# A change to a kernel

A Trainium2 kernel in Tile. Each change is traced through the code before it is run; then its result is given, and at the end why.

## The inputs

From the reference program:

~~~python
D_MODEL = 1024
BATCH = 1
SEQ = 256
DEPTH = 4
N_MIXERS = 3
D_FF = 2816
EPS = 1e-6
GDN_HEADS = 8
GDN_DK = 128
GDN_DV = 128
GDN_CONV = 4
GDN_CHUNK = 64
SC_WIDTH = 3
NSA_HEADS = 16
NSA_KV_HEADS = 4
NSA_GROUP = NSA_HEADS // NSA_KV_HEADS
NSA_DH = 64
CMP_BLOCK = 32
CMP_STRIDE = 16
CMP_HIDDEN = 256
SLC_BLOCK = 64
SLC_TOPK = 16
N_LOCAL = 2
WINDOW = 512
NSA_Q_BLOCK = 32
ROPE_THETA = 10000.0
NEG = -1e30
FORCE = 1e9
N_GDN = (DEPTH + 2) // 3
N_SC = (DEPTH + 1) // 3
N_NSA = DEPTH // 3
kernel_name = "hybrid_gdn_shortconv_nsa_macaron"
~~~

The reference program's inputs, by name, type and shape:

~~~text
x: float32 [1, 256, 1024]
positions: int32 [1, 256]
ffn_norm: float32 [4, 2, 1024]
ffn_w_gate_up: float32 [4, 2, 1024, 5632]
ffn_w_down: float32 [4, 2, 2816, 1024]
mixer_norm: float32 [4, 1024]
gdn_w_in: float32 [2, 1024, 4112]
gdn_conv_w: float32 [2, 4, 3072]
gdn_A_log: float32 [2, 8]
gdn_dt_bias: float32 [2, 8]
gdn_out_norm: float32 [2, 128]
gdn_w_out: float32 [2, 1024, 1024]
sc_w_in: float32 [1, 1024, 3072]
sc_conv_w: float32 [1, 3, 1024]
sc_w_out: float32 [1, 1024, 1024]
nsa_w_in: float32 [1, 1024, 2608]
nsa_q_norm: float32 [1, 64]
nsa_k_norm: float32 [1, 3, 64]
nsa_cmp_pe: float32 [1, 2, 32, 64]
nsa_cmp_w1: float32 [1, 2, 2048, 256]
nsa_cmp_b1: float32 [1, 2, 256]
nsa_cmp_w2: float32 [1, 2, 256, 64]
nsa_cmp_b2: float32 [1, 2, 64]
nsa_w_out: float32 [1, 1024, 1024]
~~~

## The kernel

This version passes the check below. Parts that the changes do not touch are left out, as marked.

~~~python
from contextlib import ExitStack
import concourse.bass as bass
import concourse.tile as tile
from concourse import mybir
from concourse._compat import with_exitstack
F32 = mybir.dt.float32
F32R = mybir.dt.float32r
BF16 = mybir.dt.bfloat16
I32 = mybir.dt.int32
AF = mybir.ActivationFunctionType
OP = mybir.AluOpType
AX = mybir.AxisListType
D = 1024
S = 256
DFF = 2816
KT = D // 128
FT = DFF // 128
EPS = 1e-6
ROPE_THETA = 10000.0
PI, TWO_PI = 3.1415925, 6.283185307179586
# ... lines 21 to 26 stand in the diff
        self.nc = tc.nc
        self.raw_pool = ctx.enter_context(tc.tile_pool(name="raw", bufs=self.LOADS))
        self.part_pool = ctx.enter_context(tc.tile_pool(name="parts", bufs=self.ROOM))
        self.srcs, self.halves, self.last, self.kept = [], [], {}, set()
        self.raw, self.parts = {}, {}
        self.loaded = self.high = self.low = self.retired = self.freed = 0
    def add(self, srcs, halves):
        first, piece = len(self.srcs), len(self.halves) // 2
        self.srcs += srcs
        for n, view in halves:
            self.last[first + n] = len(self.halves)
            self.halves.append((first + n, view))
        return list(range(piece, len(self.halves) // 2))
    def keep(self, srcs):
        first = len(self.srcs)
        self.srcs += srcs
        self.kept.update(range(first, len(self.srcs)))
        return list(range(first, len(self.srcs)))
    def plain(self, c):
        return self.raw[c]
    def release(self, c):
        self.kept.remove(c)
        self.last[c] = -1
        self.free()
    def free(self):
        while self.freed < self.loaded and self.freed not in self.kept and self.last[self.freed] < self.low:
# ... lines 53 to 55 left out
    def view(t, dims):
# ... lines 57 to 60 left out
        return t[:, :n].rearrange(f"p ({' '.join(names)}) -> p {' '.join(names)}", **dict(zip(names, dims)))
    def load(self):
        while self.loaded < min(self.freed + self.LOADS, len(self.srcs)):
            src = self.srcs[self.loaded]
            raw = self.view(self.raw_pool.tile([128, 2048], F32, name="raw"), src.shape[1:])
# ... lines 66 to 81 left out
        raw = self.half(g)
# ... lines 83 to 93 left out
    def ahead(self, i, engine=None):
        while self.high < min(2 * i + 2, len(self.halves), self.retired + self.ROOM):
# ... lines 96 to 100 left out
        while self.low < self.high:
# ... lines 102 to 112 left out
def kernel_body(ctx, tc, plan, a, out):
    nc = tc.nc
    ctx.enter_context(tc.manual_schedule())
    const = ctx.enter_context(tc.tile_pool(name="const", bufs=1))
    big = ctx.enter_context(tc.tile_pool(name="big", bufs=1))
    work = ctx.enter_context(tc.tile_pool(name="work", bufs=2))
    psum = ctx.enter_context(tc.tile_pool(name="psum", bufs=1, space=bass.MemoryType.PSUM))
    W = Weights(tc, ctx)
    def bank(tag="acc"):
        return psum.tile([128, 512], F32, name=tag, tag=tag, bufs=4)
    def mid():
        return bank("mid")
    def b8(dt, name, shape=(KT, S)):
        return big.tile([128, *shape], dt, name=name, tag="b8", bufs=10)
    def t2(name, shape=(2, S), dt=F32):
        return work.tile([128, *shape], dt, name=name, tag="t2", bufs=8)
    def add_pairs(w):
        w = w.rearrange("(k p) (t n) -> p k t n", p=128, t=2)
        ids = []
        for c in range(0, w.shape[3], 256):
            ids += W.add([w[:, h:h + 4, :, c:c + 256] for h in (0, 4)],
                         [(h, lambda r, s=s: r[:, :, :, s * 128:(s + 1) * 128]) for s in range(2) for h in range(2)])
        return ids
    def add_rows(w, rows):
        w = w.rearrange("(k p) n -> p k n", p=128)
        ids = []
        for c in range(0, rows // 128, 2):
            ids += W.add([w[:, c:c + 2]], [(0, lambda r, s=s: r[:, s:s + 1]) for s in range(2)])
        return ids
    def add_cols(w, c0, n):
        w = w.rearrange("(k p) n -> p k n", p=128)
        ids = []
        for c in range(c0, c0 + n, 512):
            ids += W.add([w[:, h:h + 4, c:c + 512] for h in (0, 4)],
                         [(h, lambda r, s=s: r[:, :, s * 256:(s + 1) * 256]) for s in range(2) for h in range(2)])
        return ids
    def add_wide(w, c):
        w = w.rearrange("(k p) n -> p k n", p=128)
        return W.add([w[:, h:h + 4, c:c + 512] for h in (0, 4)],
                     [(h, lambda r, s=s: r[:, 2 * s:2 * s + 2]) for h in range(2) for s in range(2)])
    steps = []
    for kind, layer, i in plan:
        if kind == "ffn":
# ... lines 156 to 164 stand in the diff
            steps.append((add_wide(w, 1536), add_wide(w, 2048), add_wide(w, 0), add_cols(w, 1024, 512),
                          add_wide(w, 512), W.keep([w1[0, 0], w1[0, 1]]), W.keep([w1[1, 0], w1[1, 1]]),
                          add_rows(a["nsa_w_out"][i], D)))
        if kind == "sc":
            w = a["sc_w_in"][i]
            steps.append((add_pairs(w[:, D:]), add_cols(w, 0, D), add_rows(a["sc_w_out"][i], D)))
    xin = b8(F32, "xin", (2, D))
    norm_rows = t2("norm_rows", (128,))[:96]
    nc.sync.dma_start(norm_rows[:64], a["ffn_norm"].rearrange("l i (k p) -> (l i k) p", p=128))
    nc.scalar.dma_start(norm_rows[64:], a["mixer_norm"].rearrange("l (k p) -> (l k) p", p=128))
    for c in range(0, D, 512):
        nc.sync.dma_start(xin[:, :, c:c + 512], a["x"][0, :, c:c + 512].rearrange("(t p) d -> p t d", p=128))
    W.load()
    ij = const.tile([128, 128], I32, name="ij")
    nc.gpsimd.iota(ij, pattern=[[1, 128]], base=0, channel_multiplier=-1)
    ident = const.tile([128, 128], F32, name="ident")
    nc.vector.tensor_scalar(ident, ij, 0.0, None, op0=OP.is_equal)
    ones = const.tile([128, 128], F32, name="ones")
    nc.vector.memset(ones, 1.0)
    neghalf = const.tile([128, 16], F32, name="neghalf")
    nc.vector.memset(neghalf, -0.5)
    def busy(times):
        p = mid()
        for _ in range(times):
            nc.tensor.matmul(p[:, :128], ones, ident, start=True, stop=True)
    x = const.tile([128, KT, S], F32, name="x")
# ... lines 191 to 197 left out
    def norm_start():
        n = Normed()
        n.hi, n.lo = b8(F32R, "xhi"), b8(F32R, "xlo")
        n.sq = b8(F32, "sq")
# ... lines 202 to 216 left out
    def norm_sums(n):
# ... lines 218 to 220 left out
        n.r = work.tile([128, 2], F32, name="rcol")
        nc.vector.tensor_scalar(n.r, p[:, :2], 1.0 / D, EPS, op0=OP.mult, op1=OP.add)
        nc.gpsimd.tensor_tensor(n.r, n.r, neghalf[:, :2], op=OP.pow)
    def norm_rows(n):
# ... lines 225 to 227 left out
        p = bank()[:, :S]
        nc.tensor.matmul(p, ones, dg, start=True, stop=True)
        W.lo()
        n.rb = work.tile([128, S], F32, name="rb")
# ... lines 232 to 238 left out
    def rest(steps):
        while True:
            try:
                next(steps)
# ... lines 243 to 253 left out
    def add_rows_steps(pieces, inputs, ktiles, scale, next_col, engine=None):
        outs = [pair("mid") for _ in range(4)]
        nn = None
        for q, j in enumerate(pieces):
            last = q == len(pieces) - 1
# ... lines 259 to 261 left out
            for kk, m in ([(kk, m) for m in range(0, KT, 2) for kk in range(2)] if last else
# ... lines 263 to 265 left out
                for s in range(2):
                    sl = slice((m + s) * 128, (m + s + 1) * 128)
                    mm3(outs[m // 2][:, s], (hi[:, sl], lo[:, sl]), inputs(k), k == 0 and s == 0, k == ktiles - 1)
                if last and kk == 1:
                    nc.vector.scalar_tensor_tensor(x[:, m:m + 2], outs[m // 2], scale, x[:, m:m + 2],
# ... lines 271 to 313 left out
    def dense(j, n):
        acc = pair()
# ... lines 316 to 320 left out
    def two_first(pieces, n):
        accs = [dense(pieces[0], n), pair()]
        W.use(pieces[1])
        for k in range(KT):
# ... lines 325 to 328 left out
            if k == 5:
                norm_rows(n)
                W.ahead(pieces[0] + 3)
            two_cols(pieces[1], accs[1], [k], n)
        W.retire(pieces[1])
        W.ahead(pieces[1] + 3)
        return accs
    def ffn(pieces, n, next_col, loads):
        gu, dn = pieces
        hh, hl = [], []
        def tail(m, acc):
# ... lines 340 to 350 left out
            if m % 8 == 0:
                hh.append(b8(F32R, "hhi"))
                hl.append(b8(F32R, "hlo"))
# ... lines 354 to 357 left out
        accs = two_first(gu, n)
        for m in range(2):
            tail(m, accs[m])
        for m in range(2, FT):
            acc = dense(gu[m], n)
# ... lines 363 to 373 left out
    def sc(pieces, n, next_col):
        cx, bs, outs = pieces
        sc_consts()
        y = b8(F32, "sc_y")
        zh, zl = b8(F32R, "sc_zh"), b8(F32R, "sc_zl")
        def tail(m, acc, rb2):
# ... lines 380 to 388 left out
            for j in (1, 2):
                w = sc_taps[:, (2 - j) * 8 + m:(2 - j) * 8 + m + 1]
                nc.vector.scalar_tensor_tensor(yc[:, j:], c[:, :S - j], w, yc[:, j:], op0=OP.mult, op1=OP.add)
            W.lo()
            nc.gpsimd.tensor_mul(y[:, m], yc, n.rb)
        accs = two_first(cx, n)
        rb2 = work.tile([128, S], F32, name="rb2", bufs=1)
        nc.vector.tensor_mul(rb2, n.rb, n.rb)
        for m in range(2):
            tail(m, accs[m], rb2)
        for m in range(2, KT):
            tail(m, dense(cx[m], n), rb2)
        for m in range(0, KT, 2):
            acc = dense(bs[m // 2], n)
# ... lines 403 to 410 left out
        return add_rows_out(outs, lambda k: (zh[:, k], zl[:, k]), KT, 1.0, next_col)
# ... lines 412 to 414 left out
    dram = ctx.enter_context(tc.tile_pool(name="dram", bufs=1, space=bass.MemoryType.DRAM))
    def small(name, shape, dt=F32):
        return work.tile([128, *shape], dt, name=name, bufs=1)
    def gdn_masks():
# ... lines 419 to 444 left out
        if not hasattr(G, "identb"):
# ... lines 446 to 450 left out
    def gdn_loads(g, i):
# ... lines 452 to 454 left out
        nc.gpsimd.dma_start(wab, a["gdn_w_in"][i, :, 4 * D:].rearrange("(k p) n -> p k n", p=128))
        g.rows = small("adt", (2, 8))
        for t, x in enumerate(("gdn_A_log", "gdn_dt_bias")):
            src = a[x][i]
            nc.gpsimd.dma_start(g.rows[:, t], bass.AP(tensor=src.tensor, offset=src.offset, ap=[[0, 128], [1, 8]]))
        g.on = small("onorm", (1,))
        nc.gpsimd.dma_start(g.on, a["gdn_out_norm"][i].rearrange("(p o) -> p o", o=1))
        yield
        if not hasattr(G, "tri"):
# ... lines 464 to 472 left out
    def gdn_decays(g, n):
        p = mid()[:16, :S]
        for k in range(KT):
            mm3(p, [v[:, k] for v in g.ab], (n.hi[:, k], n.lo[:, k]), k == 0, k == KT - 1)
        c = t2("abrows", (S,))[:16]
# ... lines 478 to 498 left out
        s, s2, q = small("gs", (2, 8)), small("gs2", (2, 8)), small("gq", (2, 8))
# ... lines 500 to 527 left out
    def tiles(j, n, engine=None, other=None):
        acc = pair()
        W.use(j)
        for k in range(KT):
            if k:
                yield
            two_cols(j, acc, [k], n)
            converted(k, engine, other)
        W.retire(j)
        return [acc]
    class Dense:
        def __init__(self, work):
            self.tails, self.done = [], 0
            self.steps, self.finished = self.run(work), False
        def run(self, work):
            for products, tail in work:
                acc = yield from products
                self.tails.append(tail(acc))
                yield
            self.finished = True
        def pump(self):
            self.tails = [t for t in self.tails if next(t, self) is not self]
        def fill(self, steps):
            for _ in range(steps):
                next(self.steps, None)
                self.done += 1
                self.pump()
        def until(self, step):
            self.fill(max(0, step - self.done))
        def meet(self, condition):
            while not condition():
                self.fill(1)
        def products(self):
            for _ in self.steps:
                self.done += 1
                self.pump()
    def l2(name, shape=(2, S), dt=F32):
        return work.tile([128, *shape], dt, name=name, tag="l2", bufs=5)
    def wait(steps):
        for _ in range(steps):
# ... lines 568 to 573 stand in the diff
    LK = 20
# ... lines 575 to 580 stand in the diff
    LE = 0
    LF = 5
    C1 = 2
    C2 = 6
    C3 = 1
    def conv(t, taps, tiles, o):
        for s, m in enumerate(tiles):
            nc.scalar.activation(o[:, s], t[:, s], AF.Copy, scale=taps[:, 72 + m:73 + m])
        yield from wait(C1)
        for s, m in enumerate(tiles):
            for j in (1, 2, 3):
                c = (3 - j) * 24 + m
                nc.vector.scalar_tensor_tensor(o[:, s, j:], t[:, s, :S - j], taps[:, c:c + 1], o[:, s, j:],
                                               op0=OP.mult, op1=OP.add)
        yield from wait(C2)
# ... lines 596 to 602 stand in the diff
        iv, ivt = b8(F32, "giv", (16, 128)), b8(F32, "givt", (16, 128))
        for half in range(2):
            h = Gdn()
            h.keys = h.roots = h.values = 0
            h.ga = b8(F32, "ga", (4, 2, 2, 128))
            k = b8(F32, "gk", (4, 4, 128))
            h.k2 = k[:, :2]
            h.kd, h.kE, h.qd = (k[:, q] for q in range(3))
            h.iv, h.ivt = iv[:, 8 * half:8 * half + 8], ivt[:, 8 * half:8 * half + 8]
            h.K, h.sv = [None, None], sv[:, half]
            h.gates = [k[:, 3]]
            H.append(h)
        def scaled(acc):
            while not hasattr(n, "rb"):
                yield
            t = t2("g_t")
            nc.vector.tensor_mul(t, acc, n.rb[:, None, :].to_broadcast([128, 2, S]))
            yield
            return t
        def two_heads():
            return mid().rearrange("p (x t c) -> p x t c", x=2, t=2)
        def turned(x):
            p = two_heads()
            for e in range(2):
                for t in range(2):
                    nc.tensor.transpose(p[:, e, t], x[:, e, t * 128:(t + 1) * 128], ident)
            return p
        def products(k, x):
            p = two_heads()
            for e in range(2):
                for t in range(2):
                    c = slice(t * 128, (t + 1) * 128)
# ... lines 635 to 641 left out
        def decayed(p):
# ... lines 643 to 657 left out
            done.add(("decays", p))
            yield
        def keys_in(p, acc):
# ... lines 661 to 664 left out
            while "steps" not in done:
                yield
            yield from conv(t, g.taps, (8 + 2 * p, 9 + 2 * p), k)
            nc.scalar.activation(t, k, AF.Tanh, scale=0.5)
            yield from wait(C3)
            nc.vector.scalar_tensor_tensor(k, t, 1.0, k, op0=OP.add, op1=OP.mult)
            yield from wait(LT)
            while ("decays", p) not in done:
                yield
            pk = turned(k)
            pa = products(k, k)
            yield from wait(LP)
            nc.vector.tensor_mul(f.ga[:, e:e + 2, :, 1], pa, f.ga[:, e:e + 2, :, 0])
            squares(pk, q, e, 1)
            nc.scalar.activation(f.k2[:, :, e:e + 2], pk.rearrange("p x t c -> p t x c"), AF.Copy)
            m = n2[:, q, e:e + 2].rearrange("p h t -> p (h t)")
            nc.vector.tensor_scalar(m, ss[:, q, e:e + 2, :, 1].rearrange("p h t -> p (h t)"), 4 * EPS, None, op0=OP.add)
            f.keys += 2
            yield from wait(LS)
            nc.gpsimd.tensor_tensor(f.sv[:, 2 * e:2 * e + 4], m, G.half[:, :4], op=OP.pow)
            f.roots += 2
            yield from wait(LK)
            for x in range(2):
                h = 2 * p + x
                nc.scalar.activation(f.kd[:, e + x], f.kd[:, e + x], AF.Copy, scale=g.ekd[:, h:h + 1])
                nc.scalar.activation(f.kE[:, e + x], f.kE[:, e + x], AF.Copy, scale=g.egc[:, h:h + 1])
        def queries_in(p, acc):
# ... lines 692 to 698 stand in the diff
            while ("decays", 3) not in done:
                yield
            nc.scalar.activation(o, o, AF.Silu)
            yield from wait(LQ)
            pk = turned(o)
            pa = products(f.K[p % 2], o)
            nc.gpsimd.tensor_mul(f.qd[:, e:e + 2], o[:, :, 128:], f.qd[:, e:e + 2])
            yield
# ... lines 707 to 715 stand in the diff
                yield
# ... lines 717 to 726 stand in the diff
                    c = 2 * (e + x) + t
                    nc.scalar.activation(f.v[:, c], pv[:, x, t], AF.Copy, scale=f.sv[:, c:c + 1])
# ... lines 729 to 736 stand in the diff
                yield
# ... lines 738 to 744 stand in the diff
                while h.keys < 4:
                    yield
                nc.vector.reciprocal(d[:, q], n2[:, q])
                nc.vector.tensor_mul(d[:, q], d[:, q], g.beta[:, :, 4 * q:4 * q + 4].rearrange("p t h -> p h t"))
                h.D = d[:, q].rearrange("p h t -> p (h t)")
                nc.vector.tensor_scalar(nD[:, q], h.D, -1.0, None, op0=OP.mult)
                h.B = h.ga.rearrange("p h t s c -> p (h t) s c")[:, :, 1]
                nc.vector.tensor_mul(h.B, h.B, nD[:, q, :, None].to_broadcast([128, 8, 128]))
# ... lines 753 to 759 stand in the diff
            nc.gpsimd.iota(T.bitcast(I32), pattern=[[-2, 16], [1, 32]], base=0, channel_multiplier=0)
            nc.vector.tensor_copy(V, T.bitcast(I32))
            nc.vector.tensor_scalar(V, V, G.odd[:, :1], None, op0=OP.is_equal)
            yield from wait(4)
# ... lines 764 to 771 stand in the diff
            for k in range(31):
                e, c = k // 2 + 1, 31 - k
                if e == 1:
                    nc.vector.scalar_tensor_tensor(V[:, 0, k + 1:], M[:, k, k + 1:], V[:, 0, k:k + 1],
                                                   V[:, 0, k + 1:], op0=OP.mult, op1=OP.add)
                    continue
                t = T[:, :e * c].rearrange("p (e c) -> p e c", c=c)
                nc.vector.tensor_mul(t, M[:, k:k + 1, k + 1:].to_broadcast([128, e, c]),
                                     V[:, :e, k:k + 1].to_broadcast([128, e, c]))
                nc.vector.tensor_add(V[:, :e, k + 1:], V[:, :e, k + 1:], t)
# ... lines 782 to 793 stand in the diff
            h = H[q]
            iv, ivt = ([v[:, 4 * x:4 * x + 4] for x in range(2)] for v in (h.iv, h.ivt))
            B = [h.B[:, 4 * x:4 * x + 4] for x in range(2)]
            for x in range(2):
                p = four(tag)
                for y in range(4):
                    nc.tensor.transpose(p[:, y], iv[x][:, y], ident)
                nc.scalar.activation(ivt[x], p, AF.Copy)
            yield
            for n in (32, 64):
                r = 128 if n == 32 else 64
                mask = (G.m1 if n == 32 else G.m2).rearrange("p (a b c) -> p a b c", b=2, c=n)[:, None, :, 0]
                blocks = [[v.rearrange("p y (a b c) -> p y a b c", b=2, c=n)[:, :, :, z] for v in vs]
                          for z, vs in enumerate((ivt, iv))]
                def narrow():
                    p = bank(tag)[:, :256].rearrange("p (y c) -> p y c", y=4)
                    return p, p.rearrange("p y (a c) -> p y a c", c=n)
                pt = []
                for x in range(2):
                    p, pn = narrow()
                    for y in range(4):
                        nc.tensor.matmul(p[:, y], B[x][:, y], blocks[0][x][:, y], start=True, stop=True)
                    t = t2("g_pt", (4, r))
                    if n == 32:
                        nc.vector.memset(t, 0.0)
# ... lines 819 to 822 left out
                    pt.append((t, tn))
                yield
                for x in range(2):
# ... lines 826 to 828 left out
                    if n == 32:
                        p2, p2n = narrow()
                        for y in range(4):
                            nc.tensor.matmul(p2[:, y], iv[x][:, y], pt[x][1][:, y], start=True, stop=True)
# ... lines 833 to 835 left out
        def scan(q, tag):
            h = H[q]
            D = h.D.rearrange("p (e t) -> p e t", t=2)
            v = h.v.rearrange("p (e t) c -> p e t c", t=2)
            iv, wT = h.iv, h.ivt[:, :4]
# ... lines 841 to 845 left out
            p = every(lambda e, o: nc.tensor.matmul(o, iv[:, 2 * e], v[:, e, 0], start=True, stop=True))
            nc.vector.tensor_mul(v[:, :, 0], p, D[:, :, 0, None].to_broadcast([128, 4, 128]))
            p = every(lambda e, o: nc.tensor.matmul(o, h.kE[:, e], iv[:, 2 * e + 1], start=True, stop=True))
# ... lines 849 to 851 left out
            nc.scalar.activation(h.S, p, AF.Copy)
            h.o = [every(lambda e, o: nc.tensor.matmul(o, h.ga[:, e, 0, 0], v[:, e, 0], start=True, stop=True))]
            yield
            def new(e, o):
                nc.tensor.matmul(o, iv[:, 2 * e + 1], v[:, e, 1], start=True, stop=False)
                nc.tensor.matmul(o, wT[:, e], h.S[:, e], start=False, stop=True)
            p = every(new)
            nc.vector.tensor_mul(v[:, :, 1], p, D[:, :, 1, None].to_broadcast([128, 4, 128]))
            yield
            def out(e, o):
                nc.tensor.matmul(o, h.qd[:, e], h.S[:, e], start=True, stop=False)
                nc.tensor.matmul(o, h.ga[:, e, 1, 0], v[:, e, 1], start=False, stop=True)
            h.o.append(every(out))
            yield
        z = []
        def finish(q, t, tag):
            h = H[q]
            junk = t2("g_osq", (128,))
            rf = small(f"g_rf{t}", (4,))
            for e in range(4):
                nc.scalar.activation(junk, h.o[t][:, e], AF.Square, accum_out=rf[:, e:e + 1])
            o = t2("g_o", (4, 128))
            nc.vector.tensor_mul(o, h.o[t], h.gates[t])
            nc.vector.scalar_tensor_tensor(rf, rf, 1.0 / 128, cq[:, q, :, t], op0=OP.mult, op1=OP.add)
            nc.gpsimd.tensor_tensor(rf, rf, neghalf[:, :4], op=OP.pow)
            yield
            nc.vector.tensor_mul(o, o, rf[:, :, None].to_broadcast([128, 4, 128]))
            yield
            p = four(tag)
            for e in range(4):
                nc.tensor.transpose(p[:, e], o[:, e], ident)
            c = slice(t * 128, (t + 1) * 128)
            if not z:
                z.extend((b8(F32R, "gzh"), b8(F32R, "gzl")))
            zh, zl = (y[:, 4 * q:4 * q + 4, c] for y in z)
# ... lines 887 to 896 stand in the diff
        next(decays)
        norm_rows(n)
        def decay_steps():
            yield from wait(2)
            next(decays)
            yield
            next(decays)
            done.add("steps")
            yield from wait(LD)
            next(decays)
            for p in range(4):
                yield from wait(LE)
                for _ in decayed(p):
                    yield from wait(LF)
        dense.tails.append(decay_steps())
        dense.tails.append(lanes())
        dense.meet(lambda: "inverses" in done)
        both = [merges(q, "mid") for q in range(2)]
        for _ in both[0]:
            next(both[1], None)
            dense.fill(F1)
        dense.meet(lambda: {("queries", 0), ("queries", 1), ("gates", 0)} <= done and H[0].values == 2)
        def outputs(q, tag):
            nc.vector.tensor_scalar(cq[:, q], ss[:, q, :, :, 0], 128 * EPS, 128 * EPS * EPS, op0=OP.mult, op1=OP.add)
            s, f = scan(q, tag), [finish(q, t, tag) for t in range(2)]
# ... lines 922 to 926 left out
        for _ in range(F2):
            next(first)
            dense.fill(F3)
        dense.products()
        dense.meet(lambda: not dense.tails)
        rows = add_rows_steps(outs, lambda k: (z[0][:, k], z[1][:, k]), KT, 1.0, next_col)
# ... lines 933 to 940 left out
    def rows_of(dst, src):
        nc.gpsimd.dma_start(dst, bass.AP(tensor=src.tensor, offset=src.offset, ap=[[0, 128], [1, dst.shape[1]]]))
    def nsa_loads(g, i):
# ... lines 944 to 968 left out
        if not hasattr(G, "identb"):
# ... lines 970 to 1000 left out
        c = b8(F32, "nsa_c", (1792,))
        g.rope = c[:, :768].rearrange("p (q x t d) -> p q x t d", q=3, x=2, t=2)
        g.vc = c[:, 768:1792].rearrange("p (g x d) -> p g x d", g=4, x=4)
        for q, w in ((0, 0), (1, 2), (2, 3)):
            for h in range(2):
                own, other = (g.rows[:, w, None, 32 * x:32 * x + 32].to_broadcast([128, 2, 32]) for x in (h, 1 - h))
                f = slice(32 * h, 32 * h + 32)
# ... lines 1008 to 1012 left out
    def wide(js, n, engine=None):
        accs = [bank(), bank()]
        for q, j in enumerate(js):
            W.use(j)
            for kk in range(4):
                k = 4 * q + kk
                wh, wl = W.part(j, kk)
                for t in range(2):
                    if k or t:
                        yield
                    xh, xl = (v[:, k, t * 128:(t + 1) * 128] for v in (n.hi, n.lo))
                    nc.tensor.matmul(accs[t], xh, wh, start=k == 0, stop=False)
                    nc.tensor.matmul(accs[t], xh, wl, start=False, stop=False)
                    nc.tensor.matmul(accs[t], xl, wh, start=False, stop=k == KT - 1)
                    converted(2 * kk + t, engine)
            W.retire(j)
        return accs
    def nsa(pieces, n, next_col, g):
        sel, win, q0, cc, q1, w1k, w1v, outs = pieces
# ... lines 1032 to 1037 left out
        gates = small("ngates", (2, 16, 3))
        r2 = small("nr2", (2,))
        def gate_products():
            p = bank()[:48, :S]
# ... lines 1042 to 1046 left out
        def gates_in(acc):
            c = t2("gate_rows", (S,))[:48]
            nc.scalar.activation(c, acc, AF.Copy)
            rh = small("nrh", (2,))
            nc.vector.tensor_scalar(rh, n.r, 0.5, None, op0=OP.mult)
            yield from wait(2)
            p = mid()[:, :96].rearrange("p (t c) -> p t c", t=2)
            for t in range(2):
                nc.tensor.transpose(p[:, t], c[:, t * 128:(t + 1) * 128], ident[:48, :48])
            yield
            for t in range(2):
                nc.scalar.activation(gates[:, t], p[:, t].rearrange("p (h x) -> p h x", x=3), AF.Tanh,
                                     scale=rh[:, t:t + 1])
            yield
            nc.vector.tensor_scalar(gates, gates, 0.5, 0.5, op0=OP.mult, op1=OP.add)
            ready.add("gates")
        kv2 = b8(F32, "kv2", (2, 4, S))
        blk = [l2("blk", (8, 4, 15)) for _ in range(2)]
        def cc_in(s, acc):
            while not hasattr(n, "rb"):
                yield
            ev = t2("ev")
            nc.vector.tensor_mul(ev, acc, n.rb[:, None, :].to_broadcast([128, 2, S]))
            yield from wait(2)
            nc.gpsimd.dma_start(kv2[:64, s, 1::2], ev[64:])
            nc.gpsimd.dma_start(kv2[64:, s, 0::2, :S - 1], ev[:64, :, 1:])
            nc.scalar.activation(kv2[:64, s, 0::2], ev[:64], AF.Copy)
            nc.scalar.activation(kv2[64:, s, 1::2, :S - 1], ev[64:, :, 1:], AF.Copy)
            yield from wait(14 if s == 0 else 8)
            while s and "blk" not in ready:
# ... lines 1077 to 1084 left out
        def compress(s, ws):
            while ("blk", s) not in ready:
# ... lines 1087 to 1102 left out
        def compressed(s, ph):
# ... lines 1104 to 1116 left out
            if s == 0:
# ... lines 1118 to 1139 left out
                for x in range(2):
                    r = slice(64 * x, 64 * x + 64)
                    nc.vector.tensor_copy(kc2[r, :, x, :15], p[r, :60].rearrange("p (g c) -> p g c", c=15))
            else:
# ... lines 1144 to 1155 left out
                for x in range(4):
                    r = slice(32 * x, 32 * x + 32)
# ... lines 1158 to 1161 left out
        kv = b8(F32, "kv", (2, 2, 512))
        kr = small("nkr", (2, 2, 4))
        kT = [b8(F32R, x, (2, 4, S)) for x in ("kTh", "kTl")]
        def root(r, t, scale):
            nc.vector.tensor_scalar(r, r, r2[:, t:t + 1], EPS, op0=OP.mult, op1=OP.add)
            flat = r if len(r.shape) == 2 else r.rearrange("p a b -> p (a b)")
            nc.gpsimd.tensor_tensor(flat, flat, neghalf[:, :flat.shape[1]], op=OP.pow)
            yield from wait(3)
            nc.vector.tensor_scalar(r, r, n.r[:, t:t + 1], scale, op0=OP.mult, op1=OP.mult)
        def rotate(src, cos, sin, shape):
# ... lines 1172 to 1174 left out
            for h in range(2):
                f, o = slice(32 * h, 32 * h + 32), slice(32 - 32 * h, 64 - 32 * h)
# ... lines 1177 to 1180 left out
        def branch_in(br, accs):
            for t in range(2):
                nc.scalar.activation(kv[:, t, br, :256], accs[t][:, :256], AF.Copy)
                nc.scalar.activation(kv[:, t, br, 256:], accs[t][:, 256:], AF.Copy, scale=n.r[:, t:t + 1])
                sq = t2("ksq", (4, 64))
                nc.scalar.activation(sq, accs[t][:, :256].rearrange("p (g d) -> p g d", d=64), AF.Square)
# ... lines 1187 to 1189 left out
            while br == 0:
# ... lines 1191 to 1193 left out
            for t in range(2):
                yield from root(kr[:, t], t, 1.0)
                x = kv[:, t, :, :256].rearrange("p b (g d) -> p b g d", d=64)
# ... lines 1197 to 1199 left out
                for b in range(2):
# ... lines 1201 to 1208 left out
                    c = slice(t * 128, (t + 1) * 128)
# ... lines 1210 to 1214 left out
        def queries_in(b, accs):
            f = Q[b] = Gdn()
            f.qr = b8(F32R, "qr", (8, S))
            qs = b8(F32, "qs", (2048,))
            f.qs = qs[:, :1024].rearrange("p (g t) -> p g t", t=S)
            f.pc = qs[:, 1024:1536].rearrange("p (t g c) -> p t g c", t=2, g=2)
            for t in range(2):
                c = slice(t * 128, (t + 1) * 128)
                x = accs[t].rearrange("p (h d) -> p h d", d=64)
                sq = t2("qsq", (8, 64))
                nc.scalar.activation(sq, x, AF.Square)
                yield
                r = work.tile([128, 8], F32, name="nqr")
                nc.vector.tensor_reduce(r, sq, axis=AX.X, op=OP.add)
                yield from root(r, t, 0.125)
                q = t2("qs", (8, 64))
                nc.vector.tensor_mul(q, x, r[:, :, None].to_broadcast([128, 8, 64]))
                y, sn = rotate(q, g.rope[:, 0, 0, t, None, :], g.rope[:, 0, 1, t, None, :], [128, 8, 64])
                yield from wait(2)
                p = four()
                for h in range(4):
                    nc.tensor.transpose(p[:, h], q[:, 2 * h:2 * h + 2], ident)
                yield
                nc.scalar.activation(f.qs[:, :, c], p, AF.Copy)
                nc.vector.tensor_add(y, y, sn)
                yield from wait(0)
                d = [t2("qd", (4, 2, 64), F32R) for _ in range(2)]
                ym = [y[:, 4 * m:4 * m + 4] for m in range(2)]
                for m in range(2):
                    nc.scalar.activation(d[m][:, :, 0], ym[m], AF.Copy)
                yield from wait(0)
                for m in range(2):
                    nc.gpsimd.tensor_sub(d[m][:, :, 1], ym[m], d[m][:, :, 0])
                yield from wait(3)
                for m in range(2):
                    p = four()
                    for h in range(4):
                        nc.tensor.transpose(p[:, h], d[m][:, h].bitcast(F32), ident)
                    yield
                    nc.scalar.activation(f.qr[:, 4 * m:4 * m + 4, c], p, AF.Copy)
            ready.add(("queries", b))
            while ("compressed", 0) not in ready:
                yield
            yield from wait(0)
            yield from compressed_weights(b)
            ready.add(("pc", b))
        def compressed_weights(b):
            f = Q[b]
            p = mid()[:, :256].rearrange("p (t h c) -> p t h c", t=2, c=16)
            for t in range(2):
                for i in range(4):
                    nc.tensor.matmul(p[:, t, 2 * i:2 * i + 2], f.qs[:, i, t * 128:(t + 1) * 128],
# ... lines 1267 to 1271 left out
            m = work.tile([128, 2, 8], F32, name="ncm")
# ... lines 1273 to 1281 left out
            for t in range(2):
                nc.vector.scalar_tensor_tensor(m[:, t], gates[:, t, 8 * b:8 * b + 8, 0], g.any[:, t:t + 1], m[:, t],
# ... lines 1284 to 1292 left out
        def cc_item(s):
            return tiles(cc[s], n), lambda acc: cc_in(s, acc[0])
        dense = Dense([(wide(sel, n), lambda accs: branch_in(0, accs)),
                       (wide(win, n, nc.gpsimd), lambda accs: branch_in(1, accs)),
                       (wide(q0, n, nc.gpsimd), lambda accs: queries_in(0, accs)),
                       (gate_products(), gates_in), cc_item(0), cc_item(1),
                       (wide(q1, n), lambda accs: queries_in(1, accs)),
                       (compress(0, w1k), lambda ph: compressed(0, ph)),
                       (compress(1, w1v), lambda ph: compressed(1, ph))])
        dense.fill(10)
        norm_sums(n)
        dense.fill(2)
        norm_rows(n)
        nc.vector.scalar_tensor_tensor(r2, n.r, 1.0 / 64, n.r, op0=OP.mult, op1=OP.mult)
        dense.meet(lambda: ("queries", 0) in ready and ("kr", 1) in ready and "gates" in ready and dense.done >= 80)
        z = []
        items = [(h, t, x) for h in range(4) for t in range(2) for x in range(4)]
# ... lines 1310 to 1312 left out
        def scores(h, t, x):
# ... lines 1314 to 1320 left out
            nm, sm = work.tile([128, 2], F32, name="nnm", bufs=4), work.tile([128, 2], F32, name="nsm", bufs=4)
# ... lines 1322 to 1328 left out
            nc.vector.tensor_mul(sm, sm, gates[:, t, 4 * h + x, 1:])
# ... lines 1330 to 1342 left out
        def values(h, t, x):
            if (t, x) == (0, 0):
                PO[h] = pair()
                nc.tensor.matmul(PO[h], G.identb, zero[:, :1, None].to_broadcast([128, 2, S]), start=True, stop=False,
                                 skip_group_check=True)
            c = slice(t * 128, (t + 1) * 128)
            o = PO[h][64 * (x % 2):64 * (x % 2) + 64, x // 2, c]
            pt = PT.pop((h, t, x))
            for b in range(2):
                for k in range(t + 1):
                    nc.tensor.matmul(o, kv[:, k, b, 256 + 64 * h:320 + 64 * h], pt[:, b, k], start=False,
                                     stop=False, skip_group_check=True)
        def head_out(h):
# ... lines 1356 to 1359 left out
            if not z:
                z.extend((b8(F32R, "nzh"), b8(F32R, "nzl")))
            hs = slice(2 * h, 2 * h + 2)
            nc.scalar.activation(z[0][:, hs], PO[h], AF.Copy)
            nc.vector.tensor_sub(z[1][:, hs], PO[h], z[0][:, hs])
        rows = add_rows_steps(outs, lambda k: (z[0][:, k], z[1][:, k]), KT, 1.0, next_col, nc.gpsimd)
        taken, done = 0, 0
        running = []
        for q in range(len(items) + 3):
            if q == 16:
                dense.meet(lambda: ("queries", 1) in ready)
            for part in "stcv":
                if part == "s" and q < len(items):
                    running.append(scores(*items[q]))
                    next(running[-1])
                if part == "c" and 1 <= q <= len(items):
                    next(running.pop(0), None)
                if part == "t" and 2 <= q < len(items) + 2:
                    turned(*items[q - 2])
                if part == "v" and 3 <= q:
                    values(*items[q - 3])
            while 8 * done + 10 <= q and ("pc", done // 2) in ready and ("compressed", 1) in ready:
                head_out(done)
                done += 1
# ... lines 1384 to 1386 left out
            if dense.tails or not dense.finished:
                dense.fill(3)
                for _ in range(0):
                    dense.pump()
            if tag == "mid" and dense.finished and ("queries", 1) in ready:
                tag, switched = "acc", q
            if tag == "acc" and q >= switched + 3:
                for _ in range(1):
                    if taken < 8 * done:
# ... lines 1396 to 1399 left out
    for kind, layer, i in plan:
        cols.append((layer * 2 + i) * 8 if kind == "ffn" else 64 + layer * 8)
    cols.append(None)
# ... lines 1403 to 1432 left out
    for q, (kind, layer, i) in enumerate(plan):
        if kind == "ffn":
            then = (plan[q + 1:q + 2] or plan[:1])[0]
            n = ffn(steps[q], n, cols[q + 1], loads_of(then[0], then[2]))
        if kind == "gdn":
            n = gdn(steps[q], n, cols[q + 1], g)
        if kind == "nsa":
            n = nsa(steps[q], n, cols[q + 1], g)
        if kind == "sc":
            n = sc(steps[q], n, cols[q + 1])
# ... lines 1443 to 1446 left out
_INS = ["x", "positions", "ffn_norm", "ffn_w_gate_up", "ffn_w_down", "mixer_norm",
        "gdn_w_in", "gdn_conv_w", "gdn_A_log", "gdn_dt_bias", "gdn_out_norm", "gdn_w_out",
# ... lines 1449 to 1452 left out
def build(inputs, plan=PLAN):
# ... lines 1454 to 1464 left out
    outs = [nc.dram_tensor(f"out_{i}_dram", shape, _mybir.dt.from_np(_np.dtype(dtype)),
                           kind="ExternalOutput").ap() for i, (shape, dtype) in enumerate(_OUTS)]
    with _tile.TileContext(nc) as tc:
        kernel_body(tc, plan, args, outs[0])
# ... lines 1469 to 1474 left out
~~~

## The check

Each version is built for the chip and then run in the instruction-level simulator with its race detector on. The run must end, and the outputs must be finite and agree with the reference within bounds. A version can fail by a data race, a semaphore race, a deadlock, NaN or inf, wrong values, a read of memory that it has not written, or a refusal by the build. The simulator fills memory that was never written with NaN and refuses most reads of bytes that still belong to an earlier tile. Tile gives a tile its slot at its first write; tiles of one tag take their slots in the order in which the code first writes them, while other ready work may be reordered; a deadlock over slots is found when the kernel is built.

## Change 1, to the kernel above

~~~diff
--- before.py
+++ after.py
@@ -21,6 +21,7 @@
 TWO_PI_PARTS = (6.28125, 0.0019350051879882812, 3.0199159819e-07)
 ROUND = 12582912.0
 GELU = 0.7978845608028654
+GDN_ORDER = "k0 v0 k1 v1 g0 g1 q0 q1".split()
 class Weights:
     ROOM, LOADS = 6, 4
     def __init__(self, tc, ctx):
@@ -156,9 +157,11 @@
             steps.append((add_pairs(a["ffn_w_gate_up"][layer, i]), add_rows(a["ffn_w_down"][layer, i], DFF)))
         if kind == "gdn":
             w = a["gdn_w_in"][i]
-            kv = [add_cols(w, d + c, 512) for c in (0, 512) for d in (D, 2 * D)]
-            steps.append((kv, [add_wide(w, 3 * D + c) for c in (0, 512)], add_cols(w, 0, D),
-                          add_rows(a["gdn_w_out"][i], D)))
+            units = {}
+            for u in GDN_ORDER:
+                c = D * "qkvg".index(u[0]) + 512 * int(u[1])
+                units[u] = (add_wide if u[0] == "g" else add_cols)(w, *([c] if u[0] == "g" else [c, 512]))
+            steps.append((units, add_rows(a["gdn_w_out"][i], D)))
         if kind == "nsa":
             w = a["nsa_w_in"][i]
             w1 = a["nsa_cmp_w1"][i].rearrange("s (h m p) n -> s h p m n", h=2, p=128)
@@ -568,6 +571,8 @@
             yield
     LD = 10
     F1 = 2
+    QW = 1
+    VW = 0
     F2 = 3
     F3 = 3
     F4 = 3
@@ -575,6 +580,7 @@
     LQ = 4
     LV = 12
     LM = 7
+    LI = 3
     LS = 8
     LT = 5
     LP = 2
@@ -596,7 +602,7 @@
     def four(tag="mid"):
         return bank(tag).rearrange("p (x c) -> p x c", x=4)
     def gdn(pieces, n, next_col, g):
-        kv, gs, qs, outs = pieces
+        units, outs = pieces
         ss = small("ss", (2, 4, 2, 2))
         cq, n2, sv = small("gcq", (2, 4, 2)), small("n2", (2, 4, 2)), small("gsv", (2, 8))
         done, H = set(), []
@@ -692,7 +698,7 @@
             q, e = p // 2, 2 * (p % 2)
             f = H[q]
             t = yield from scaled(acc)
-            while "lanes" not in done:
+            while QW and "lanes" not in done:
                 yield
             o = t2("g_q")
             yield from conv(t, g.taps, (2 * p, 2 * p + 1), o)
@@ -707,9 +713,16 @@
             squares(pk, q, e, 0)
             nc.vector.tensor_mul(f.ga[:, e:e + 2, :, 0], pa, f.ga[:, e:e + 2, :, 0])
             done.add(("queries", p))
+        def room(h):
+            if not hasattr(h, "v"):
+                w = b8(F32, "gv", (16, 128))
+                h.v, h.S = w[:, :8], w[:, 8:12]
+                h.gates.append(w[:, 12:])
         def values_in(p, acc):
             f, e = H[p // 2], 2 * (p % 2)
             t = yield from scaled(acc)
+            while VW and "lanes" not in done:
+                yield
             o = t2("g_vc")
             yield from conv(t, g.taps, (16 + 2 * p, 17 + 2 * p), o)
             while ("decays", 3) not in done or f.roots < e + 2:
@@ -717,10 +730,7 @@
             nc.scalar.activation(o, o, AF.Silu)
             yield from wait(LV)
             pv = turned(o)
-            if not hasattr(f, "v"):
-                w = b8(F32, "gv", (16, 128))
-                f.v, f.S = w[:, :8], w[:, 8:12]
-                f.gates.append(w[:, 12:])
+            room(f)
             yield
             for x in range(2):
                 for t in range(2):
@@ -729,8 +739,9 @@
             f.values += 1
         def gates_in(q, accs):
             h = H[q]
-            while ("decays", 3) not in done or not hasattr(h, "v"):
-                yield
+            while ("decays", 3) not in done:
+                yield
+            room(h)
             for t in range(2):
                 nc.scalar.activation(h.gates[t], accs[t].rearrange("p (e c) -> p e c", e=4), AF.Silu,
                                      scale=n.r[:, t:t + 1])
@@ -738,7 +749,7 @@
             done.add(("gates", q))
         def lanes():
             db = dram.tile([4, 16, 32, 32], F32, name="db", bufs=2)
-            di = dram.tile([4, 16, 32, 32], F32, name="di", bufs=2)
+            di = dram.tile([2, 4, 16, 16, 32], F32, name="di", bufs=2)
             d, nD = small("gD", (2, 4, 2)), small("gnD", (2, 8))
             for q in range(2):
                 h = H[q]
@@ -753,7 +764,7 @@
                 yield from wait(2)
                 for b in range(4):
                     r = slice(32 * b, 32 * b + 32)
-                    nc.scalar.dma_start(db[b, 8 * q:8 * q + 8].rearrange("m e c -> e m c"), h.B[r, :, r])
+                    (nc.sync if q else nc.scalar).dma_start(db[b, 8 * q:8 * q + 8].rearrange("m e c -> e m c"), h.B[r, :, r])
                 if q == 0:
                     yield
             V, T = (H[1].ivt[:, 4 * x:4 * x + 4].rearrange("p x (y c) -> p (x y) c", c=32) for x in range(2))
@@ -764,8 +775,8 @@
             M = H[0].ivt
             nc.gpsimd.memset(iv, 0.0)
             flat = db.rearrange("b m e c -> (b m) (e c)")
-            nc.scalar.dma_start(M.rearrange("p x c -> p (x c)"),
-                                bass.AP(tensor=flat.tensor, offset=flat.offset, ap=[[0, 2], [1024, 64], [1, 1024]]))
+            for r in range(2):
+                nc.scalar.dma_start(M[64 * r:64 * r + 64].rearrange("p x c -> p (x c)"), flat)
             yield from wait(LM)
             M = M.rearrange("p x (y c) -> p (x y) c", c=32)
             T = T.rearrange("p e c -> p (e c)")
@@ -782,12 +793,12 @@
                 yield
             done.add("lanes")
             yield
-            for r in range(2):
-                nc.scalar.dma_start(di.rearrange("b m (i r) c -> (b m) r i c", r=2)[:, r], V[64 * r:64 * r + 64])
-            yield from wait(4)
+            nc.scalar.dma_start(di.rearrange("r b m i c -> (r b m) i c"), V)
+            yield from wait(LI)
             for b in range(4):
-                r = slice(32 * b, 32 * b + 32)
-                nc.scalar.dma_start(iv[r, :, r], di[b].rearrange("m e c -> e m c"))
+                for r in range(2):
+                    (nc.sync if r else nc.scalar).dma_start(
+                        iv[32 * b + r:32 * b + 32:2, :, 32 * b:32 * b + 32], di[r, b].rearrange("m i c -> i m c"))
             yield from wait(5)
             done.add("inverses")
         def merges(q, tag):
@@ -887,10 +898,15 @@
             nc.scalar.activation(zh, p, AF.Copy, scale=g.on)
             nc.vector.scalar_tensor_tensor(zl, p, g.on, zh, op0=OP.mult, op1=OP.subtract)
             yield
-        dense = Dense([(tiles(kv[2 * q + x][e], n), lambda acc, p=2 * q + e, f=f: f(p, acc[0]))
-                       for q in range(2) for x, f in enumerate((keys_in, values_in)) for e in range(2)]
-                      + [(wide(gs[q], n), lambda accs, q=q: gates_in(q, accs)) for q in range(2)]
-                      + [(tiles(qs[p], n), lambda acc, p=p: queries_in(p, acc[0])) for p in range(4)])
+        work = []
+        for u, ids in units.items():
+            q = int(u[1])
+            if u[0] == "g":
+                work.append((wide(ids, n), lambda accs, q=q: gates_in(q, accs)))
+            else:
+                f = dict(q=queries_in, k=keys_in, v=values_in)[u[0]]
+                work += [(tiles(ids[e], n), lambda acc, p=2 * q + e, f=f: f(p, acc[0])) for e in range(2)]
+        dense = Dense(work)
         dense.fill(9)
         norm_sums(n)
         decays = gdn_decays(g, n)
~~~

### Trace

1. Hunks in order.
 - `GDN_ORDER` is a new module constant.
 - The plan's gdn step becomes a dict `units` plus the output rows. It touches the weight stream `W` and its piece ids.
 - `QW = 1`, `VW = 0` and `LI = 3` are new constants.
 - `gdn` unpacks `units, outs`.
 - `queries_in` gets its wait guarded by `QW`.
 - `room(h)` takes over the `gv` tile (tag `b8`, 10 slots). `values_in` calls it and gains a `VW` wait.
 - `gates_in` drops its wait on `h.v` and calls `room(h)`.
 - `di` becomes `[2, 4, 16, 16, 32]` in DRAM.
 - The `db` stores for q = 1 move to `nc.sync`.
 - The `M` load becomes two 64-partition DMAs.
 - The `di` store becomes one DMA, and the `iv` loads become eight DMAs on two queues with partition step 2.
 - The list for `Dense` is built in a local `work`.

2. Weight order and offsets. `c = D * "qkvg".index(u[0]) + 512 * int(u[1])` gives k0 = 1024, v0 = 2048, k1 = 1536, v1 = 2560, g0 = 3072, g1 = 3584, q0 = 0, q1 = 512. The old list `for c in (0, 512) for d in (D, 2 * D)` gave 1024, 2048, 1536, 2560, then wide 3072 and 3584, then 0..1023. The streams are equal. Old `add_cols(w, 0, D)` looped c = 0, 512, which is now two calls with two sources and four halves each, so the ids are identical. `add_cols` returns two pieces, so `ids[e]` with e = 0, 1 is in range; `add_wide` returns two pieces for `wide`, whose `js` covers k = 0..7.

3. Consumption order. `units.items()` keeps insertion order. For k0 the work is p = 0, 1 with `keys_in`; v0 is p = 0, 1 with `values_in`; k1 and v1 are p = 2, 3; then g0, g1; then q0 (p = 0, 1) and q1 (p = 2, 3). The old list had the same sequence, so `W.use` and `W.retire` see pieces in the order loaded. The lambdas bind `p`, `f` and `q` as defaults, so late binding does no harm. The generators `tiles(...)` and `wide(...)` receive evaluated arguments.

4. Does the local `work = []` shadow the tile pool `work`? It does, for all of `gdn` and the functions nested in it. Printed allocations there go through names such as `small`, `t2`, `b8`, `bank` and `four`, all defined outside `gdn` and so not touched by the local name. No printed line inside `gdn` says `work.tile`: `finish` uses `t2` and `small`, `lanes` uses `small` and `dram.tile`. Parts of `gdn` are left out (for example in `decayed` and `scan`); the printed lines show no clash. The removed names `kv`, `gs` and `qs` have no printed reader left in `gdn`. The new `q` and `f` of `gdn` are shadowed by locals or parameters in the printed helpers.

5. The query and value waits. `while QW and "lanes" not in done` is the old condition, and `while VW and ...` never loops. Neither adds a yield, so tail timing is unchanged there.

6. `room` and `gates_in`. `h.gates` starts as `[k[:, 3]]`; `room` appends `w[:, 12:]`, giving two entries before `h.gates[t]` is read for t = 0, 1. Whichever of `values_in` and `gates_in` comes first creates `gv`, and `hasattr` stops a second creation. Regions: `h.v` is rows 0..7, `h.S` 8..11, gate 12..15 of 16, which are disjoint. `gates[1]` is written by the activation with no read before it. `h.v` is written per `c = 2*(e+x)+t`: e = 0 gives 0..3 and e = 2 gives 4..7, complete once `values == 2`; the meet before the first scan still demands that for `H[0]`.

7. Can creating `gv` earlier jam tag `b8`? Live tiles at the peak are xhi, xlo, giv, givt, two ga, two gk and two gv: 10 of 10. `sq` is a possible eleventh holder, but the gates wait on `("decays", 3)`, and `decays` is created after `norm_sums(n)`. The earlier layer's tiles have their readers ahead in code. `gzh` and `gzl` come in `finish`, whose place relative to the last products is not moved by this hunk. No new wait cycle appears; the removed wait even lets the gate accumulators in PSUM be read sooner.

8. `db` on two queues. q = 0 stores `db[b, 0:8]` from `nc.scalar` and q = 1 stores `db[b, 8:16]` from `nc.sync`, in disjoint rows. The `M` load reads all of `flat`. The Trainium skill says two DMAs are not ordered by engine or queue and that the completion semaphore must be waited on. `db` is a pool tile and the stores and loads name it, so the generated waits cover both queues. On SP the new stores may hold later weight loads until `h.B` is multiplied, but that multiply stands earlier in the code and needs only pieces already loaded, so no cycle forms.

9. The `M` load. Old: `ap=[[0, 2], [1024, 64], [1, 1024]]`, two copies of 64 rows by 1024. New: `M[64 * r:64 * r + 64]` is [64, 8, 128], flattened to [64, 1024], and `flat` is [4·16, 32·32] = [64, 1024]. Both copies land as before, and all 128 partitions are written before the lane loop.

10. The `di` store. `V` is `H[1].ivt[:, 0:4]` reshaped to [128, 16, 32], with partition 64r + 16b + m. `di.rearrange("r b m i c -> (r b m) i c")` has strides 8192·4 = 32768 for r, 8192 for b and 512 for m, so it collapses to [128, 16, 32]. All of `di` is written: 2·4·16·16·32 = 65536 elements, the old 4·16·32·32.

11. The `iv` loads. Old row e of block b held e = 2i + r. New destination `iv[32*b + r:32*b + 32:2, ...]`: b = 0, r = 0 gives partitions 0, 2, ..., 30; b = 1, r = 1 gives 33, ..., 63; b = 3, r = 1 gives 97, ..., 127. Each has 16 partitions, 16 rows and 32 columns. Source `di[r, b].rearrange("m i c -> i m c")` is [16, 16, 32], with i on the partition axis: partition 32b + 2i + r receives e = 2i + r. The mapping agrees, for example b = 2, i = 5, r = 1 goes to partition 75, which is e = 11.

12. Is a partition step of 2 legal? The skill's one-row rule on dim 0 is stated for compute engines. For DMA it warns about whole-partition steps in non-leading dims; here the step is in the leading dim, and later dims stay in the row. Last-dim runs are contiguous 32 fp32, and per-engine descriptors number far below 65,535. Nothing cited forbids it, though whether the builder takes a stepped partition slice rests on its own code.

13. Overlap of the r = 0 and r = 1 loads. Their partitions interleave without common bytes, so running on two queues is no race. If tracking uses ranges, the second merely waits. Before them stands `nc.gpsimd.memset(iv, 0.0)` on the same tile, ordered by the generated waits; `merges` reads `iv` after "inverses" and likewise depends on all eight.

14. `LI = 3` replaces 4: "inverses" comes one pump earlier. Every data dependency remains in the tiles; only interleaving of `mid` and `t2` allocations moves by a step. A slot cycle from that is conceivable but no printed line shows one.

15. Forecast: the order of weights and work is unchanged and the DRAM layout maps element for element. The riskiest new access is the step-2 `iv` load, closed by `iv[32 * b + r:32 * b + 32:2, :, ...]` against `"m i c -> i m c"` with the step in dim 0. Residual doubt lies in the shadowed `work` in unprinted lines and a refused partition stride. A pass is expected.

Verdict before the run: it passes the check (chance of passing: 84 in 100).

### Result

The version passed the check.

## Why change 1 passed

A near version deadlocked:

~~~text
DeadlockException: Deadlock detected!
Tile raw_3934 (needed by I-3935, InstDMACopy from kernel.py::71) is waiting for a slot of tag 'raw' (without tag= or offset=, a tile's tag is its name) of pool 'raw' (bufs=4); all of that tag's slots are held by raw_3398, raw_3546, raw_3593, raw_3696.
Tile g_pt_3739 (needed by I-3740, InstMemset from kernel.py::828) is waiting for a slot of tag 't2' of pool 'work' (bufs=8); all of that tag's slots are held by g_pt_3723, g_pt_3731, g_q_3614, g_t_3716, g_vc_3524, g_vc_3527, g_vc_3530, g_vc_3533.
[cut]
~~~

From that version to this one:

~~~diff
--- before.py
+++ after.py
@@ -22,5 +22,5 @@
 ROUND = 12582912.0
 GELU = 0.7978845608028654
-GDN_ORDER = "k0 g0 k1 g1 v0 v1 q0 q1".split()
+GDN_ORDER = "k0 v0 k1 v1 g0 g1 q0 q1".split()
 class Weights:
     ROOM, LOADS = 6, 4
@@ -573,5 +573,5 @@
     F1 = 2
     QW = 1
-    VW = 1
+    VW = 0
     F2 = 3
     F3 = 3
@@ -581,4 +581,5 @@
     LV = 12
     LM = 7
+    LI = 3
     LS = 8
     LT = 5
@@ -749,5 +750,5 @@
         def lanes():
             db = dram.tile([4, 16, 32, 32], F32, name="db", bufs=2)
-            di = dram.tile([4, 16, 32, 32], F32, name="di", bufs=2)
+            di = dram.tile([2, 4, 16, 16, 32], F32, name="di", bufs=2)
             d, nD = small("gD", (2, 4, 2)), small("gnD", (2, 8))
             for q in range(2):
@@ -764,5 +765,5 @@
                 for b in range(4):
                     r = slice(32 * b, 32 * b + 32)
-                    nc.scalar.dma_start(db[b, 8 * q:8 * q + 8].rearrange("m e c -> e m c"), h.B[r, :, r])
+                    (nc.sync if q else nc.scalar).dma_start(db[b, 8 * q:8 * q + 8].rearrange("m e c -> e m c"), h.B[r, :, r])
                 if q == 0:
                     yield
@@ -793,10 +794,10 @@
             done.add("lanes")
             yield
-            for r in range(2):
-                nc.scalar.dma_start(di.rearrange("b m (i r) c -> (b m) r i c", r=2)[:, r], V[64 * r:64 * r + 64])
-            yield from wait(4)
+            nc.scalar.dma_start(di.rearrange("r b m i c -> (r b m) i c"), V)
+            yield from wait(LI)
             for b in range(4):
-                r = slice(32 * b, 32 * b + 32)
-                nc.scalar.dma_start(iv[r, :, r], di[b].rearrange("m e c -> e m c"))
+                for r in range(2):
+                    (nc.sync if r else nc.scalar).dma_start(
+                        iv[32 * b + r:32 * b + 32:2, :, 32 * b:32 * b + 32], di[r, b].rearrange("m i c -> i m c"))
             yield from wait(5)
             done.add("inverses")
~~~

The riskiest place is the `t2` ring of 8 slots, shared by `g_t`, `g_vc`, `g_q` and the merges' `g_pt`. The rule comes from the message and `bufs=8`: a new tile waits until a holder's last reader has run, and that reader must not stand behind the wait.

In the near version `VW = 1` parks every value tail at `while VW and "lanes" not in done:`. The ids `g_vc_3524`, `3527`, `3530`, `3533` are three apart, which fits four tails resumed in one pump, each emitting a tile and two scaled copies. Each `g_vc` then stays held through `C1`, `C2` and `LV` = 12 until `turned(o)`. The merges begin meanwhile: four `g_vc`, one `g_q`, one `g_t` and two `g_pt` make 8, and `g_pt_3739` finds no slot. The full `raw` ring is likely the consequence: weights behind the stalled work are not consumed.

Here `VW = 0` removes the wait on "lanes" (the values still wait for `("decays", 3)` and `f.roots` while holding `g_vc`), and `k0 v0 k1 v1 g0 g1 q0 q1` brings them ahead of the gates, so their `g_vc` tiles can be transposed and freed before the merges. The starting kernel had this same order and no such wait. Which of the order and `VW` alone suffices is not run.

The DRAM relayout also keeps its values: row e = 2i + r reaches partition 32b + e.

The trace in hindsight. Steps 2 and 3 decided it by showing the same stream and work order as before; step 5 noted that the `VW` loop never runs, without saying what it would cost. Steps 9 to 11 recount correctly: 65536 elements, and partition 75 for b = 2, i = 5, r = 1. Step 14 named a slot cycle as conceivable but never counted the eight `t2` slots, the real risk. Step 8 guessed that weight loads share SP, since the line of that DMA is left out, and step 4 rested on unprinted lines for the name `work`. The pass settles the doubts of steps 4, 12 and 14 for this build; it settles nothing about the chip.

To carry over. When a change reorders generator work or adds a wait to it, count how many tiles of each shared tag the parked or jointly resumed generators hold when the next user of that tag allocates.
